# A change to a kernel

A Trainium2 kernel in Tile. Each change is traced through the code before it is run; then its result is given, and at the end why.

## The inputs

From the reference program:

~~~python
D_MODEL = 1024
BATCH = 1
SEQ = 128
DEPTH = 2
DEC_BATCH = 1
DEC_SEQ = 1024
PAST_LEN = 128
GRID_W = 64
POS_BASE = 10000.0
D_MIX = D_MODEL
W_GROUP = D_MIX // 4
N_DIR = 2
M_HEADS = 4
M_HD = W_GROUP // M_HEADS
M_CHUNK = 64
POOL_WINDOWS = (2, 4, 8, 16)
POOL_GC = W_GROUP // len(POOL_WINDOWS)
G_HEADS = 4
G_HD = W_GROUP // G_HEADS
G_CHUNK = 128
S_HEADS = 4
S_HD = W_GROUP // S_HEADS
S_GROUPS = 2
S_STATE = 128
S_CONV = 3
S_CHUNK = 64
D_FF = 2816
FFN_CONV = 3
ALPHA = (2 * DEPTH) ** 0.25
BETA = (8 * DEPTH) ** -0.25
LN_EPS = 1e-5
M_COLS = 4 * W_GROUP + 2 * N_DIR * M_HEADS
P_COLS = W_GROUP
G_COLS = 2 * W_GROUP
S_XBC = W_GROUP + 2 * S_GROUPS * S_STATE
S_COLS = W_GROUP + S_XBC + N_DIR * S_HEADS
D_IN = M_COLS + P_COLS + G_COLS + S_COLS
kernel_name = 'hybrid_mlstm_pool_gmlp_ssd_diffusion_step'
~~~

The reference program's inputs, by name, type and shape:

~~~text
x_prompt: float32 [1, 128, 1024]
x_sample: float32 [1, 1024, 1024]
state_mlstm_c: float32 [1, 2, 2, 4, 64, 64]
state_mlstm_n: float32 [1, 2, 2, 4, 64]
state_mlstm_m: float32 [1, 2, 2, 4]
state_ssd: float32 [1, 2, 2, 4, 64, 128]
c: float32 [1, 1024]
c_ctx: float32 [1024]
w_ada: float32 [2, 1024, 6144]
b_ada: float32 [2, 6144]
w_in: float32 [2, 1024, 2840]
b_igate: float32 [2, 2, 4]
b_fgate: float32 [2, 2, 4]
mlstm_norm_g: float32 [2, 256]
w_pool: float32 [2, 4, 64, 64]
pool_scale: float32 [2, 256]
w_spatial: float32 [2, 4, 128, 128]
b_spatial: float32 [2, 4, 128]
ssd_conv_w: float32 [2, 3, 768]
ssd_conv_b: float32 [2, 768]
ssd_dt_bias: float32 [2, 2, 4]
ssd_a_log: float32 [2, 2, 4]
ssd_d: float32 [2, 4]
ssd_norm_g: float32 [2, 256]
w_out: float32 [2, 1024, 1024]
ln1_g: float32 [2, 1024]
ln1_b: float32 [2, 1024]
ffn_w_up: float32 [2, 1024, 5632]
ffn_conv_w: float32 [2, 3, 5632]
ffn_conv_b: float32 [2, 5632]
ffn_w_down: float32 [2, 2816, 1024]
ln2_g: float32 [2, 1024]
ln2_b: float32 [2, 1024]
~~~

## The kernel

This version passes the check below. Parts that the changes do not touch are left out, as marked.

~~~python
import math
from contextlib import ExitStack
from itertools import chain
import concourse.bass as bass
import concourse.tile as tile
from concourse import mybir
from concourse._compat import with_exitstack
from concourse.masks import make_identity
F32 = mybir.dt.float32
F32R = mybir.dt.float32r
AF = mybir.ActivationFunctionType
ALU = mybir.AluOpType
ADD, SUB, MUL, MAX, MIN, POW = ALU.add, ALU.subtract, ALU.mult, ALU.max, ALU.min, ALU.pow
PS = bass.MemoryType.PSUM
P = 128
D = 1024
NL = 2
KD = D // P
NT = 9
CTX = 8
NCOL = 1160
NTOK = 1152
BLK = 386
HB = 290
HT = 2 * HB
AN = 1154
FF = 2816
NF = FF // P
EPS = 1e-5
WB = 4
ALPHA = (2 * NL) ** 0.25
NEG = -1e30
def hcol(i):
    return 2 + P * i if i < CTX else 1028
TOKP = (
# ... lines 36 to 39 left out
CONVP = (
# ... lines 41 to 45 left out
def kernel_body(ctx: ExitStack, tc: tile.TileContext, a, dump=None, layers=NL):
    nc = tc.nc
    V, S, G, T, Q = nc.vector, nc.scalar, nc.gpsimd, nc.tensor, nc.sync
    cp = ctx.enter_context(tc.tile_pool(name="const", bufs=1))
    hp = ctx.enter_context(tc.tile_pool(name="ht", bufs=1))
    wp = ctx.enter_context(tc.tile_pool(name="w", bufs=1))
    pp = ctx.enter_context(tc.tile_pool(name="psum", bufs=1, space=PS))
    def ps():
        return pp.tile([P, 512], F32, tag="ps", name="ps", bufs=5)
    def pf():
        return pp.tile([P, 512], F32, tag="pf", name="pf", bufs=3)
    def pool(name, side=None):
        return tc.tile_pool(name=name, bufs=1, side=side, reuse_waits="tile")
    pin = tc.keep_in_program_order
    xin = [tc.dram_tile([NTOK, D], F32, name=f"xin{l}") for l in range(layers)]
    xmid = [tc.dram_tile([NTOK, D], F32, name=f"xmid{l}") for l in range(layers)]
    gate_d = [tc.dram_tile([2, 2, D], F32, name=f"gate{l}") for l in range(layers)]
    rb_d = [tc.dram_tile([NT, 2, 2, 4, P], F32, name=f"rb{l}") for l in range(layers)]
    wc_d = [tc.dram_tile([2, 8, NT], F32, name=f"wc{l}") for l in range(layers)]
    ym_d = [tc.dram_tile([NT, P, 256], F32, name=f"ym{l}") for l in range(layers)]
    pl_d = [tc.dram_tile([P, 2, NTOK], F32, name=f"pl{l}") for l in range(layers)]
    gu_d = [tc.dram_tile([P, 2, NTOK], F32, name=f"gu{l}") for l in range(layers)]
    hs_d = [tc.dram_tile([P, KD, NCOL], F32, name=f"hs{l}") for l in range(layers)]
    act_d = [tc.dram_tile([NF, P, AN], F32, name=f"act{l}") for l in range(layers)]
    ident = cp.tile([P, P], F32, name="ident")
    make_identity(nc, ident)
    masks = cp.tile([P, 2, P], F32, name="masks")
    G.memset(masks, 0.0)
    G.affine_select(out=masks[:, 0, :], in_=masks[:, 0, :], compare_op=ALU.is_ge, fill=NEG,
                    base=0, pattern=[[1, P]], channel_multiplier=-1)
    G.affine_select(out=masks[:, 1, :], in_=masks[:, 1, :], compare_op=ALU.is_ge, fill=NEG,
                    base=0, pattern=[[-1, P]], channel_multiplier=1)
    pfac = cp.tile([P, 2, 7], F32, name="pfac")
    for m, rows in enumerate(((2, 4), (8, 16))):
        for hf, w in enumerate(rows):
            for j in range(1, w // 2):
                V.memset(pfac[64 * hf:64 * hf + 64, m, j - 1:j], w / (w - j))
    half = cp.tile([P, 4], F32, name="half")
    V.memset(half, -0.5)
    HH = hp.tile([P, KD, NCOL], F32R, name="HH")
    HL = hp.tile([P, KD, NCOL], F32R, name="HL")
    PADS = ((0, 2), (1026, 1028), (1156, 1160))
    def zero_pads():
        for h in (HH, HL):
            for c0, c1 in PADS:
                G.memset(h[:, :, c0:c1].bitcast(F32), 0.0)
    zero_pads()
    condw = cp.tile([P, 2 * KD + 30], F32, name="condw")
    G.memset(condw, 0.0)
    cond = condw[:, 0:2 * KD].rearrange("p (k c) -> p k c", c=2)
    pin(Q.dma_start(out=cond, in_=a["cond"]))
    S.activation(cond, cond, AF.Silu)
    pairs = cp.tile([P, 2], F32, name="pairs")
    V.tensor_reduce(pairs, ident.rearrange("p (q r) -> p r q", r=32)[:, 0:2, :], mybir.AxisListType.X, ADD)
    small = {}
    def load_small(l):
        small[l] = sp = cp.tile([P, 250], F32, name=f"pc{l}")
        pin(Q.dma_start(out=sp, in_=a["pcol"][l]))
        V.tensor_scalar(sp[:, 202 + 8:202 + 16], sp[:, 202 + 8:202 + 16], 1.0, None, ADD)
        V.tensor_scalar(sp[:, 202 + 32:202 + 40], sp[:, 202 + 32:202 + 40], 1.0, None, ADD)
        V.tensor_scalar(sp[:, 0:24], sp[:, 0:24], 0.5, None, MUL)
    MF = [cp.tile([P, 2, 4, KD], F32, name=f"mf{l}") for l in range(layers)]
    def wprep(src, n=D, pl=None, eng=G, bufs=None, hold=lambda b: b):
        bufs = bufs or (KD - WB if pl else WB)
        hi = (pl or wp).tile([P, D], F32R, tag="wh", name="wh", bufs=bufs)
        lo = (pl or wp).tile([P, D], F32R, tag="wl", name="wl", bufs=bufs)
        raw = wp.tile([P, D], F32, tag="wr", name="wr", bufs=2)[:, :n]
        hold(Q.dma_start(out=raw, in_=src))
        S.activation(hi[:, :n], raw, AF.Copy)
        eng.tensor_tensor(lo[:, :n], raw, hi.bitcast(F32)[:, :n], SUB)
        return hi, lo
    def mm(out, l, r, start, stop):
        T.matmul(out, l, r, start=start, stop=stop)
    def fm(out, w, c0, n, hold=None):
        wh, wl = w
        for k in range(KD):
            xh, xl = HH[:, k, c0:c0 + n], HL[:, k, c0:c0 + n]
            whk, wlk = wh[:, k * P:(k + 1) * P], wl[:, k * P:(k + 1) * P]
            b = T.matmul(out, whk, xh, start=k == 0, stop=False)
            if k == 0 and hold:
                hold(b)
            mm(out, whk, xl, False, False)
            mm(out, wlk, xh, False, k == KD - 1)
    def tm(out, i, slots, n, hold=None):
        c0 = hcol(i)
        for (wh, wl), k0, kn in slots:
            for q in range(kn):
                k = k0 + q
                xh, xl = HH[:, k, c0:c0 + P], HL[:, k, c0:c0 + P]
                b = T.matmul(out, xh, wh[:, q * n:(q + 1) * n], start=k == 0, stop=False)
                if k == 0 and hold:
                    hold(b)
                mm(out, xh, wl[:, q * n:(q + 1) * n], False, False)
                mm(out, xl, wh[:, q * n:(q + 1) * n], False, k == KD - 1)
    def bada(l, s):
        return small[l][:, 202 + 8 * s:202 + 8 * s + 8]
    SECT = {0: 0, 1: 1, 3: 2, 4: 3}
    def ada_pe(l, sects, tiles, row_tile):
        for s in sects:
            for hf in range(2):
# ... lines 146 to 171 left out
                else:
# ... lines 173 to 177 left out
                    Q.dma_start(out=gate_d[l][0 if s == 2 else 1, :, hf * 512:hf * 512 + 512], in_=brow)
    def rstd(out, var, scale=1.0):
        V.tensor_scalar(out, var, scale, EPS, MUL, ADD)
        G.tensor_tensor(out, out, half[:, 0:out.shape[-1]], POW)
    def stats(z, pl, bufs=2, rs=None):
        st = pl.tile([P, 2, 6], F32, tag="st", name="st", bufs=2)
        for h in range(2):
            V.bn_stats(st[:, h, :], z[:, h * 512:(h + 1) * 512])
        mv = pl.tile([P, 2], F32, tag="mv", name="mv", bufs=max(bufs, 3))
        V.bn_aggr(mv, st.rearrange("p a b -> p (a b)"))
        rs = pl.tile([P, 1], F32, tag="rs", name="rs", bufs=bufs) if rs is None else rs
        rstd(rs, mv[:, 1:2])
        nm = pl.tile([P, 1], F32, tag="nm", name="nm", bufs=bufs)
        V.tensor_scalar(nm, mv[:, 0:1], rs, -1.0, MUL, MUL)
        return rs, nm, mv[:, 0:1]
    def stats_s(z, pl):
        junk = pl.tile([P, D], F32, tag="junk", name="junk")
        sums = pl.tile([P, 2], F32, tag="mv", name="sums", bufs=3)
        S.activation(junk, z, AF.Copy, accum_out=sums[:, 0:1])
        V.tensor_scalar(sums[:, 0:1], sums[:, 0:1], -1.0 / D, None, MUL)
        S.activation(junk, z, AF.Square, bias=sums[:, 0:1], accum_out=sums[:, 1:2])
        rs = pl.tile([P, 1], F32, tag="rs", name="rs", bufs=2)
        rstd(rs, sums[:, 1:2], 1.0 / D)
        nm = pl.tile([P, 1], F32, tag="nm", name="nm", bufs=2)
        V.tensor_tensor(nm, sums[:, 0:1], rs, MUL)
        return rs, nm, sums[:, 0:1]
    def norm(out, z, rn):
        S.activation(out, z, AF.Identity, bias=rn[1], scale=rn[0])
    def to_ht(l, which, i, xh, pl, psf=None, both=False, dve=False, spill=None, hold=lambda b: b, eng=G):
# ... lines 207 to 209 left out
        for h in range(2):
            ks = slice(4 * h, 4 * h + 4)
            hf = pl.tile([P, 4, P], F32, tag="hf", name="hf", bufs=4 if both else 2)
# ... lines 213 to 229 left out
            eng.tensor_tensor(HL[:, ks, c0:c0 + P], hf, HH.bitcast(F32)[:, ks, c0:c0 + P], SUB)
    def load_ta(l, hold=lambda b: b):
        return [(wprep(a["wta"][l, :, k0 * 280:(k0 + kn) * 280], kn * 280, eng=V, hold=hold), k0, kn)
                for k0, kn in ((0, 3), (3, 3), (6, 2))]
    def view(t, shape):
        n = 1
        for s in shape[1:]:
            n *= s
        v = t[:, 0:n]
        ax = "abcd"[0:len(shape) - 1]
        if len(ax) > 1:
            v = v.rearrange(f"p ({' '.join(ax)}) -> p {' '.join(ax)}", **dict(zip(ax[1:], shape[2:])))
        return v
    def halves(t):
        return [t[:, 0:512], t[:, 512:D]]
    def open_layer(l):
        es = ExitStack()
        pl = es.enter_context(pool("gates", side="right"))
        rp = pl.tile([P, 548], F32, name="rp")
        pin(Q.dma_start(out=rp, in_=a["prow"][l].partition_broadcast(P)))
        bigs = lambda n: lambda shape, name: view(pl.tile([P, 2368], F32, tag=f"big{n}", name=name), shape)
        VX = bigs(0)([P, NT, 4, 65], "vx")
        V.memset(VX[:, :, :, 64:65], 1.0)
        GT = pl.tile([P, NT, 24], F32, name="gt")
        return es, rp, bigs, VX, GT
    def ta_tile(i, ta, rp, VX, GT, psf):
        p = psf()
        tm(p[:, 0:280], i, ta, 280)
        S.activation(VX[:, i, :, 0:64], p[:, 0:256].rearrange("p (h e) -> p h e", e=64), AF.Copy)
        V.tensor_tensor(GT[:, i, :], p[:, 256:280], rp[:, 0:24], ADD)
    lays, wqs = {}, {}
    dev = cp.tile([P, NT], F32, name="dev")
    with ExitStack() as es:
        lp = es.enter_context(pool("entry"))
        posr = lp.tile([16, 512], F32, name="posr")
        sel = lp.tile([16, D], F32, name="sel")
        posc = lp.tile([P, 512], F32, name="posc")
        pin(Q.dma_start(out=posr, in_=a["posr"]))
        pin(Q.dma_start(out=sel, in_=a["sel"]))
# ... lines 269 to 271 left out
        def enter(i):
            x = lp.tile([P, D], F32, tag="x", name="x", bufs=NT)
            pin(Q.dma_start(out=x, in_=a["x_sample"][i * P:(i + 1) * P, :] if i < CTX else a["x_prompt"]))
            if i < CTX:
                p = pf()
                T.matmul(p, sel[:, i * P:(i + 1) * P], posr, start=True, stop=True)
                G.tensor_tensor(x[:, 512:D], x[:, 512:D], posc, ADD)
                V.tensor_tensor(x[:, 0:512], x[:, 0:512], p, ADD)
            norm(x, x, stats(x, lp, rs=dev[:, i:i + 1]))
            xs.append(x)
        def section(s, hf):
            off = s * D + hf * 512
            p = ps()
            for k in range(0, KD, 2):
                raw = lp.tile([P, 2, 512], F32, tag="wa", name="wa", bufs=4)
# ... lines 287 to 291 left out
            rows = lp.tile([P, 2, 512], F32, tag="wa", name="wa", bufs=4)[:, 0]
# ... lines 293 to 298 left out
        def modulate(k):
            for i, n in ((0, 4), (4, 4), (8, 1)):
# ... lines 301 to 305 left out
                hf = lp.tile([P, 512], F32, tag="hf", name="hf", bufs=4)[:, 0:n * P]
# ... lines 307 to 313 left out
        def q_step(k):
            (wh, wl), ks = wqs[0][0], slice(k * P, (k + 1) * P)
            for j, p in enumerate(qb):
                c = slice(BLK * j, BLK * (j + 1))
                for n, (w, x) in enumerate(((wh, HH), (wh, HL), (wl, HH))):
                    mm(p[:, 0:BLK], w[:, ks], x[:, k, c], k + n == 0, k == KD - 1 and n == 2)
# ... lines 320 to 351 left out
        V.tensor_scalar(dev, dev, ALPHA, None, MUL)
        for l in range(1, layers):
            load_small(l)
    def layer(l):
        sp = small[l]
        for c0, c1 in PADS:
            pin(Q.dma_start(out=hs_d[l][:, :, c0:c1], in_=HH.bitcast(F32)[:, :, c0:c1]))
        es, rp, bigs, VX, GT = lays[l]
        mp = es.enter_context(pool("mix"))
        def big(slot, shape, name):
            if slot < 2:
                return bigs(slot)(shape, name)
            return view(mp.tile([P, 2368], F32, tag=f"big{slot}", name=name), shape)
        V.tensor_scalar(rp[:, 36:548], rp[:, 36:548], 0.5, None, MUL)
        S.activation(rp[:, 28:36], rp[:, 28:36], AF.Exp)
        V.tensor_scalar(rp[:, 28:36], rp[:, 28:36], -1.0, None, MUL)
        ng_m, ng_s, dsk, A8 = rp[:, 36:292], rp[:, 292:548], rp[:, 24:28], rp[:, 28:36]
        def ada_tile(q):
            if q % 2:
                return mp.tile([P, 1, 512], F32, tag="wa", name="wa", bufs=2)[:, 0]
            return mp.tile([P, 512], F32, tag="th", name="wa", bufs=2)
        ada = ada_pe(l, (2, 3, 4), ada_tile, lambda: ada_tile(1))
        def tick(n):
            for _ in range(n):
                next(ada, None)
        y = GT[:, :, 8:24]
        DT = mp.tile([P, NT, 16], F32, name="dt")
        GC = mp.tile([P, NT, 4, 2, 8], F32, name="gc")
        gx = big(4, [P, 10, 144], "gx")
        gs = gx[:, 5:10]
        gv = [gs[:, n, :].rearrange("p (a b) -> p a b", b=16) for n in range(5)]
        V.scalar_tensor_tensor(gv[0], y, -1.0, y, MUL, MAX)
        S.activation(gs[:, 0, :], gs[:, 0, :], AF.Exp, scale=-1.0)
        V.tensor_scalar(gs[:, 1, :], gs[:, 0, :], 2.0, None, ADD)
        V.reciprocal(gs[:, 1, :], gs[:, 1, :])
        z, z2, q = gs[:, 0, :], gs[:, 1, :], gs[:, 2, :]
        V.tensor_tensor(z, z, gs[:, 1, :], MUL)
        V.tensor_tensor(z2, z, z, MUL)
        V.tensor_scalar(q, z2, 1.0 / 17, None, MUL)
        for n in (15, 13, 11, 9, 7, 5, 3):
            V.scalar_tensor_tensor(q, q, 1.0 / n, z2, ADD, MUL)
        V.scalar_tensor_tensor(q, q, 1.0, z, ADD, MUL)
        V.tensor_scalar(gv[3], y, 0.0, None, MAX)
        V.tensor_scalar(gv[4], y, 0.0, None, MIN)
        V.scalar_tensor_tensor(DT, gv[2], 2.0, gv[3], MUL, ADD)
        XX = gx[:, 0:5].rearrange("p a b -> p (a b)").rearrange("p (a i c) -> p a i c", a=2, c=40)
        X1, X2 = XX[:, 0], XX[:, 1]
        G.memset(XX, 0.0)
        for d in range(2):
            o = 32 * d
            V.scalar_tensor_tensor(X1[:, :, o:o + 4], gv[2][:, :, 4 * d:4 * d + 4], -2.0,
                                   gv[4][:, :, 4 * d:4 * d + 4], MUL, ADD)
            V.tensor_tensor(X1[:, :, o + 4:o + 8], DT[:, :, 8 + 4 * d:12 + 4 * d],
                            A8[:, 4 * d:4 * d + 4].unsqueeze(1).to_broadcast([P, NT, 4]), MUL)
            V.tensor_copy(X2[:, :, o:o + 4], GT[:, :, 4 * d:4 * d + 4])
        R1 = big(3, [P, 2, NTOK], "r1")
        R2 = big(4, [P, 2, NTOK], "r2")
        R3 = big(5, [P, 2, NTOK], "r3")
        LFR, IGR, BR, MR, RR, RM = R1[:, 0, :], R1[:, 1, :], R2[:, 0, :], R2[:, 1, :], R3[:, 0, :], R3[:, 1, :]
        for x, r in ((X1, LFR), (X2, IGR)):
            for i0 in (0, 4, 8):
                p = ps()
                n = min(4, NT - i0)
                for i in range(i0, i0 + n):
                    T.transpose(p[0:40, (i - i0) * P:(i - i0 + 1) * P], x[:, i, :], ident)
                S.activation(r[0:40, i0 * P:(i0 + n) * P], p[0:40, 0:n * P], AF.Copy)
        G.memset(R2[0:40], 0.0)
        G.memset(RM[0:40], 1.0)
        RMv = RM.rearrange("p (i t) -> p i t", t=P)
        G.memset(RMv[0:8, :, 0:1], 0.0)
        G.memset(RMv[32:40, :, P - 1:P], 0.0)
        MM = mp.tile([40, 3, NT + 1], F32, tag="min", name="min_")
        MIN_, RL, WCR, MO = MM[:, 0, 0:NT], MM[:, 1, 0:NT], MM[:, 2, 0:NT], MM[:, 0:2, NT]
        G.memset(MM, 0.0)
        Q.dma_start(out=MIN_[0:4, 0:1], in_=a["sm_m"][l, 0])
        Q.dma_start(out=MIN_[32:36, 7:8], in_=a["sm_m"][l, 1])
        V.tensor_tensor_scan(BR[0:8, :], RM[0:8, :], LFR[0:8, :], 0.0, MUL, ADD)
        V.tensor_tensor_scan(BR[32:40, ::-1], RM[32:40, ::-1], LFR[32:40, ::-1], 0.0, MUL, ADD)
        V.tensor_tensor_scan(MR[0:4, 0:1024], LFR[0:4, 0:1024], IGR[0:4, 0:1024], MIN_[0:4, 0:1], ADD, MAX)
        V.tensor_tensor_scan(MR[32:36, 0:1024][:, ::-1], LFR[32:36, 0:1024][:, ::-1], IGR[32:36, 0:1024][:, ::-1],
                             MIN_[32:36, 7:8], ADD, MAX)
        V.tensor_tensor_scan(MR[0:4, 1024:NTOK], LFR[0:4, 1024:NTOK], IGR[0:4, 1024:NTOK], 0.0, ADD, MAX)
        V.tensor_tensor_scan(MR[32:36, 1024:NTOK][:, ::-1], LFR[32:36, 1024:NTOK][:, ::-1],
                             IGR[32:36, 1024:NTOK][:, ::-1], 0.0, ADD, MAX)
        tv = lambda r: r.rearrange("p (i t) -> p i t", t=P)
        V.tensor_copy(MIN_[0:4, 1:8], tv(MR)[0:4, 0:7, P - 1])
        V.tensor_copy(MIN_[32:36, 0:7], tv(MR)[32:36, 1:8, 0])
        V.tensor_tensor(RR[0:40], BR[0:40], MR[0:40], SUB)
        for ty in range(2):
            for d in range(2):
                o = 32 * d + 4 * ty
                Q.dma_start(out=rb_d[l][:, ty, d].rearrange("i h t -> h i t"), in_=tv(RR)[o:o + 4])
        V.tensor_copy(RL[0:8, :], tv(RR)[0:8, :, P - 1])
        V.tensor_copy(RL[32:40, :], tv(RR)[32:40, :, 0])
        V.tensor_tensor(IGR[0:40], IGR[0:40], BR[0:40], SUB)
        V.tensor_tensor(tv(LFR)[0:40], tv(RR)[0:40], MIN_.unsqueeze(2).to_broadcast([40, NT, P]), ADD)
        V.tensor_tensor(tv(BR)[0:40], tv(IGR)[0:40], RL.unsqueeze(2).to_broadcast([40, NT, P]), ADD)
        V.tensor_copy(MO[0:4, 0:1], MR[0:4, NTOK - 1:NTOK])
        V.tensor_copy(MO[32:36, 1:2], MR[32:36, 1024:1025])
        Q.dma_start(out=a["o_m"][l, 0], in_=MO[0:4, 0:1])
        Q.dma_start(out=a["o_m"][l, 1], in_=MO[32:36, 1:2])
        S.activation(LFR[0:40], LFR[0:40], AF.Exp)
        S.activation(BR[0:40], BR[0:40], AF.Exp)
        S.activation(MR[0:40], MR[0:40], AF.Exp, scale=-1.0)
        V.tensor_tensor(WCR, RL, MIN_, ADD)
        S.activation(WCR, WCR, AF.Exp)
        for d in range(2):
            Q.dma_start(out=wc_d[l][d], in_=WCR[32 * d:32 * d + 8, :])
        WCM = mp.tile([P, 2, 2, NT], F32, name="wcm")
        WCS = mp.tile([P, 2, 4, NT], F32, name="wcs")
        for d in range(2):
            for par in range(2):
                Q.dma_start(out=WCM[64 * par:64 * par + 64, d],
                            in_=wc_d[l][d, 0:4].rearrange("(a b) i -> b a i", b=2)[par].partition_broadcast(64))
            Q.dma_start(out=WCS[:, d], in_=wc_d[l][d, 4:8].partition_broadcast(P))
        for i0 in range(0, NT, 3):
            p = ps()
            for i in range(i0, i0 + 3):
                for n, r in enumerate((IGR, LFR, BR, MR)):
                    o = ((i - i0) * 4 + n) * 40
                    T.transpose(p[:, o:o + 40], r[0:40, i * P:(i + 1) * P], ident[0:40, 0:40])
            pv = p[:, 0:480].rearrange("p (n c) -> p n c", c=40)
            gcv = GC[:, i0:i0 + 3].rearrange("p i q d h -> p (i q) d h")
            V.tensor_copy(gcv[:, :, 0, :], pv[:, :, 0:8])
            V.tensor_copy(gcv[:, :, 1, :], pv[:, :, 32:40])
        if dump is not None:
            dump("gc", GC.rearrange("p a b c d -> p (a b c d)"))
            dump("dt", DT.rearrange("p a b -> p (a b)"))
        def fm_block(w, j, pieces, dst, scale=1.0):
            p = pf()
            fm(p[:, 0:BLK], w, BLK * j, BLK)
            for c0, c1, t0 in pieces:
                S.activation(dst[:, t0:t0 + c1 - c0], p[:, c0:c1], AF.Copy, scale=scale)
            tick(1)
        QT, KT = big(1, [P, 2, NTOK], "qt") if l else QT0, big(2, [P, 2, NTOK], "kt")
# ... lines 487 to 495 left out
        def tok(i):
            return slice(i * P, (i + 1) * P)
        def bc(ap, shape):
            return ap.to_broadcast(shape)
        def decay(i, ty, d):
            e = mp.tile([P, 4, P], F32, tag="e", name="e", bufs=3)
            Q.dma_start(out=e, in_=rb_d[l][i, ty, d].partition_broadcast(P))
            G.tensor_tensor(e, e, masks[:, d].unsqueeze(1).to_broadcast([P, 4, P]), ADD)
            for h in range(4):
                S.activation(e[:, h, :], e[:, h, :], AF.Exp, bias=GC[:, i, 0, d, 4 * ty + h:4 * ty + h + 1])
            return e
        def mlstm_a(MS):
            Q.dma_start(out=MS[:, 0, :, 0, :], in_=a["sm_c"][l, :, :, 0, :])
            Q.dma_start(out=MS[:, 7, :, 1, :], in_=a["sm_c"][l, :, :, 1, :])
            for i in range(NT):
                p = ps()
                for m in range(2):
                    T.transpose(p[:, m * P:(m + 1) * P], KT[:, m, tok(i)], ident)
                kt = mp.tile([P, 256], F32, tag="kt", name="kt", bufs=3)
                S.activation(kt, p[:, 0:256], AF.Copy)
                vw = mp.tile([P, 2, 4, 65], F32, tag="t2", name="vw", bufs=2)
                for d in range(2):
                    G.tensor_tensor(vw[:, d], VX[:, i],
                                    GC[:, i, 2, d, 0:4].unsqueeze(2).to_broadcast([P, 4, 65]), MUL)
                u = ps()
                uv = u[:, 0:260].rearrange("p (a d e) -> p a d e", a=2, d=2)
                for h in range(4):
                    o = 64 * (h % 2)
                    T.matmul(uv[o:o + 64, h // 2], kt[:, h * 64:(h + 1) * 64], vw[:, :, h, :], start=True, stop=True)
                if i == CTX:
                    co = mp.tile([P, 260], F32, tag="hn", name="co")
                    S.activation(co, u[:, 0:260], AF.Copy)
                    Q.dma_start(out=a["o_c"][l], in_=co)
                    yield
# ... lines 530 to 542 left out
        def mlstm_b(MS, i):
# ... lines 544 to 548 left out
            ns = mp.tile([P, 2, 4, 65], F32, tag="t2", name="ns", bufs=2)
# ... lines 550 to 575 left out
            rd = mp.tile([P, 2, 4], F32, tag="rd", name="rd", bufs=2)
# ... lines 577 to 579 left out
            hn = mp.tile([P, 2, 4, 64], F32, tag="hn", name="hn")
            G.tensor_tensor(hn, ns[:, :, :, 0:64], rd.unsqueeze(3).to_broadcast([P, 2, 4, 64]), MUL)
            hs = mp.tile([P, 256], F32, tag="hs", name="hs", bufs=2)
            V.tensor_tensor(hs, hn[:, 0].rearrange("p a b -> p (a b)"), hn[:, 1].rearrange("p a b -> p (a b)"), ADD)
            st = mp.tile([P, 4, 6], F32, tag="hst", name="hst", bufs=2)
            mv = mp.tile([P, 4, 2], F32, tag="hmv", name="hmv", bufs=2)
# ... lines 586 to 589 left out
            rs = mp.tile([P, 4], F32, tag="hrs", name="hrs", bufs=2)
# ... lines 591 to 612 left out
        def pooling():
            PL = big(4, [P, 2, 1176], "pl")
# ... lines 615 to 626 left out
            PB = big(5, [P, 2, N0], "pb")
# ... lines 628 to 650 left out
        def pool_mix():
            wpl = mp.tile([P, 2, P], F32, tag="wpl", name="wpl")
            Q.dma_start(out=wpl, in_=a["w_pool"][l])
            (PL, PB), = pooled
            for m in range(2):
                for s0, n, t0 in ((8, 512, 0), (520, 512, 512), (1040, P, 1024)):
                    p = pf()
                    T.matmul(p[:, 0:n], wpl[:, m, :], PL[:, m, s0:s0 + n], start=True, stop=True)
                    S.activation(PB[:, m, t0:t0 + n], p[:, 0:n], AF.Copy, scale=sp[:, 24 + m:25 + m])
                Q.dma_start(out=pl_d[l][:, m, :], in_=PB[:, m, 0:NTOK])
            yield
        def gmlp_u():
            for m in range(2):
                w = wprep(a["wfm"][l, 12 + m])
                for j, pieces in TOKP:
                    p = pf()
                    fm(p[:, 0:BLK], w, BLK * j, BLK)
                    g = mp.tile([P, BLK], F32, tag="t2", name="gu", bufs=2)
                    S.activation(g, p[:, 0:BLK], AF.Copy)
                    for c0, c1, t0 in pieces:
                        Q.dma_start(out=gu_d[l][:, m, t0:t0 + c1 - c0], in_=g[:, c0:c1])
                    yield
        def gmlp_v():
            wsp = mp.tile([P, 4, P], F32, name="wsp")
            Q.dma_start(out=wsp, in_=a["w_sp"][l])
            bsp = mp.tile([P, 2, P], F32, tag="wpl", name="bsp")
# ... lines 677 to 681 left out
            for i in range(NT + 1):
                if i < NT:
                    p = pf()
                    tm(p[:, 0:256], i, tg, 256)
                    st = mp.tile([P, 6], F32, tag="gst", name="gst", bufs=2)
                    mv = mp.tile([P, 2], F32, tag="gmv", name="gmv", bufs=2)
                    rs = mp.tile([P, 1], F32, tag="grs", name="grs", bufs=2)
# ... lines 689 to 691 left out
                    vn = mp.tile([P, 256], F32, tag="hs", name="vn", bufs=2)
                    V.tensor_scalar(vn, p[:, 0:256], mv[:, 0:1], rs, SUB, MUL)
                if prev is not None:
                    gu = mp.tile([P, 2, P], F32, tag="kt", name="gut", bufs=3)
# ... lines 696 to 701 left out
                    b = mp.tile([P, 2, P], F32, tag="kt", name="gb", bufs=3)
# ... lines 703 to 708 left out
        def run(g, n=1):
            for _ in range(n):
                next(g, None)
        def conv_bx():
            BT, XS = big(5, [P, 2, NTOK], "bt"), big(4, [P, 2, NTOK], "xs")
            ssd_in.extend((BT, XS))
            for m in range(2):
                yield from fm_conv(6 + m, 2 + m, BT[:, m, :])
            for m in range(2):
                yield from fm_conv(4 + m, m, XS[:, m, :])
# ... lines 719 to 721 left out
        MS = big(3, [P, 8, 2, 2, 65], "ms")
# ... lines 723 to 735 left out
        BT, XS = ssd_in
        CT = big(2, [P, 2, NTOK], "ct")
        WSD = mp.tile([P, NT, 2, 4], F32, name="wsd")
        DTS = DT[:, :, 8:16].rearrange("p i (d h) -> p i d h", d=2)
        V.tensor_tensor(WSD, GC[:, :, 2, :, 4:8], DTS, MUL)
        XT = big(3, [P, NT, 256], "xt")
        SS = [big(0, [P, 8, 256], "sf"), big(1, [P, 8, 256], "sb")]
        for d in range(2):
            Q.dma_start(out=SS[d][:, 7 * d, :], in_=a["s_ssd"][l, d])
        def ssd_s(i, bt, xw):
# ... lines 746 to 750 left out
            if i == CTX:
                so = mp.tile([P, 512], F32, tag="hn", name="so")
# ... lines 753 to 759 left out
        def ssd_a():
            prev = None
            for i in range(NT + 1):
                if i < NT:
# ... lines 764 to 767 left out
                    bt = mp.tile([P, 256], F32, tag="kt", name="btk", bufs=3)
                    S.activation(bt, p[:, 0:256], AF.Copy)
                    S.activation(XT[:, i, :], p[:, 256:512], AF.Copy)
                    xw = mp.tile([P, 2, 4, 64], F32, tag="t2", name="xw", bufs=2)
# ... lines 772 to 777 left out
            for i in range(7):
                for d, cur, nxt in ((0, i, i + 1), (1, 7 - i, 6 - i)):
                    t = mp.tile([P, 4, 64], F32, tag="hs", name="sst", bufs=2)
# ... lines 781 to 783 left out
        def pair(i):
            return YP[:, i % 4]
# ... lines 786 to 798 left out
        def ssd_y(i, e):
# ... lines 800 to 807 left out
            if i < CTX:
# ... lines 809 to 813 left out
                yi = mp.tile([P, 2, 4, 64], F32, tag="hn", name="yi")
# ... lines 815 to 818 left out
        def load_gates():
            return [(wprep(a["wto"][l, :, s * D:(s + 1) * D]), 2 * s, 2) for s in range(4)]
        def gate_mm(i, to):
            p = pf()
            tm(p, i, to, 512, pin)
            return p
        def gate_a(i, p):
            ym = pair(i)[:, 0]
            th = (mp.tile([P, 1, 512], F32, tag="wa", name="th", bufs=2)[:, 0] if i % 2 else
                  mp.tile([P, 512], F32, tag="th", name="th", bufs=2))
            Q.dma_start(out=ym, in_=ym_d[l][i])
            S.activation(th, p, AF.Tanh, scale=0.5)
            V.scalar_tensor_tensor(ym, th[:, 0:256], 1.0, ym, ADD, MUL)
            zz = th[:, 256:512]
            V.scalar_tensor_tensor(zz, zz, 1.0, p[:, 256:512], ADD, MUL)
            return zz
        def load_pg(i):
            pg = [mp.tile([P, 2, P], F32, tag=t, name="pg", bufs=n) for t, n in (("kt", 3), ("hs", 2))]
            Q.dma_start(out=pg[0], in_=pl_d[l][:, :, tok(i)])
            Q.dma_start(out=pg[1], in_=gu_d[l][:, :, tok(i)])
            return pg
        def gate_b(i, zz, pg):
# ... lines 841 to 843 left out
            ssq = mp.tile([P, 2], F32, tag="ssq", name="ssq", bufs=2)
# ... lines 845 to 847 left out
            rs = mp.tile([P, 2], F32, tag="srs", name="srs", bufs=2)
# ... lines 849 to 876 left out
        YP = big(4, [P, 4, 2, 256], "yp")
# ... lines 878 to 894 left out
        def row(pl, tag, src, bufs=1):
            t = pl.tile([P, D], F32, tag=tag, name=tag, bufs=bufs)
            Q.dma_start(out=t, in_=src.partition_broadcast(P))
            return t
# ... lines 899 to 904 left out
        def project(tiles):
            ps_ = [[ps(), ps()] for _ in tiles]
            for k in range(KD):
                for i, p in zip(tiles, ps_):
                    c0 = hcol(i)
                    (wh, wl), xh, xl = wo[k], HH[:, k, c0:c0 + P], HL[:, k, c0:c0 + P]
                    for x, w in ((xh, wh), (xh, wl), (xl, wh)):
                        for h in range(2):
                            mm(p[h], x, w[:, h * 512:(h + 1) * 512], k == 0 and w is wh and x is xh, k == KD - 1 and x is xl)
            return ps_
        def residual(i, p):
            g1 = g1l if i < CTX else g1c
            z = op.tile([P, D], F32, tag="z", name="z", bufs=3)
            x = op.tile([P, D], F32, tag="x", name="x", bufs=3)
            Q.dma_start(out=x, in_=xin[l][i * P:(i + 1) * P, :])
            for h in range(2):
                V.tensor_tensor(z[:, h * 512:(h + 1) * 512], p[h], g1[:, h * 512:(h + 1) * 512], MUL)
            V.scalar_tensor_tensor(z, x, ALPHA if l else dev[:, i:i + 1], z, MUL, ADD)
            return z, x, stats(z, op)
        def affine(i, z, x, rn):
            norm(x, z, rn)
            V.tensor_tensor(x, x, lng, MUL)
            (V if i >= 7 else G).tensor_tensor(x, x, lnb, ADD)
            Q.dma_start(out=xmid[l][i * P:(i + 1) * P, :], in_=x)
        NP = 2
        w0, u0 = {}, {}
        def row_tile(name="row"):
            return up_.tile([P, NCOL], F32, tag="row", name=name, bufs=6)
        def plain(f, j, hold=lambda b: b):
            if f not in w0:
                w0[f] = [wprep(a["wup"][l, f + NF * part], eng=V) for part in range(2)]
                u0[f] = row_tile("ug"), row_tile("uv")
            for part in range(2):
                p = pf()
                fm(p[:, 0:HB], w0[f][part], HB * j, HB)
                hold(S.activation(u0[f][part][:, HB * j:HB * (j + 1)], p[:, 0:HB], AF.Copy))
# ... lines 941 to 969 left out
        def hi_lo(hi, lo, src, eng=V):
            S.activation(hi, src, AF.Copy)
            eng.tensor_tensor(lo, src, hi.bitcast(F32), SUB)
        def tbuf(n, dt=F32R):
            return (up_ if n < 4 else tpl).tile([P, 2, HB], dt, tag=f"t{n}", name="tc", bufs=1)
        def sum_tile():
            return up_.tile([P, D], F32, tag="sw", name="sw")
        TC = {}
# ... lines 978 to 1005 left out
        def cw(f, part):
            m = f + NF * part
            return sp[:, 26 + 4 * m:30 + 4 * m]
# ... lines 1009 to 1024 left out
        def pieces(f, out):
            rg, rv = (wp.tile([P, D], F32, tag="wr", name="wr", bufs=2) for _ in range(2))
# ... lines 1027 to 1030 left out
            def put(src):
                n = len(out)
                if n % 2 == 0:
                    slots.append([wp.tile([P, D], F32R, tag=t, name=t, bufs=WB) for t in ("wh", "wl")])
                hi, lo = (x[:, h0 if n % 2 == 0 else h1] for x in slots[-1])
                hi_lo(hi, lo, src)
                out.append((hi, lo))
# ... lines 1038 to 1055 left out
        def product(out, w, xh, xl, first):
            wh, wl = w
            for k in range(4):
                ks = slice(k * P, (k + 1) * P)
                for n, (x, y) in enumerate(((wh, xh), (wh, xl), (wl, xh))):
                    T.matmul(out, x[:, ks], y[k], start=first and k + n == 0, stop=k == 3 and n == 2,
                             skip_group_check=not first)
        def seven(f, w, ug, uv):
            A, B, C, E = {}, {}, {}, {}
# ... lines 1065 to 1070 left out
            for n, (bank, x, first) in enumerate(steps):
# ... lines 1072 to 1075 left out
                for b in range(2):
                    o1, o2 = slice(HB * b, HB * (b + 1)), slice(HT + HB * b, HT + HB * (b + 1))
                    q = bank[b]
                    if n == 0:
                        s1[b] = up_.tile([P, HB], F32, tag="s1", name="s1", bufs=2)
                        S.activation(s1[b], q, AF.Copy)
                    elif n == 1:
                        s2[b] = up_.tile([P, HB], F32, tag="s2", name="s2", bufs=2)
# ... lines 1084 to 1120 left out
        def act_split(f, r):
            hi, lo = (x[:, f % 8, :] for x in (HH, HL))
            hi_lo(hi[:, 2:2 + AN], lo[:, 2:2 + AN], r, G if f % 2 else V)
            return hi, lo
        def wdn(f, pl=None):
            return wprep(a["wdn"][l, f * P:(f + 1) * P, :], pl=pl, eng=G if f % 2 else V, bufs=3 if pl else WB)
        def ahead():
            def load(f):
                rows.append(row_tile("ar")[:, 0:AN])
                Q.dma_start(out=rows[-1], in_=act_d[l][f])
# ... lines 1131 to 1166 left out
        ACC = cpool.tile([P, NT, D], F32, name="acc")
        rp = tes.enter_context(pool("ada"))
        def act_load(f):
            r = ap.tile([P, AN], F32, tag="row", name="ar", bufs=3)
            Q.dma_start(out=r, in_=act_d[l][f])
            return act_split(f, r)
        def down(fs_, acts, ws, i, mode, p=None, last=True):
            c0 = hcol(i)
            more, p = p is not None, p or [ps(), ps()]
# ... lines 1176 to 1192 left out
        def wide():
            return rp.tile([P, D], F32, tag="wa", name="wa", bufs=3)
        twin = []
        def ada_tile(q):
            if q % 2 == 0:
                twin[:] = halves(wide())
            return twin[q % 2]
# ... lines 1200 to 1202 left out
        def stage(gi):
            if gi < len(groups):
                pl = w2 if gi % 2 else None
                loaded[gi] = [act_load(f) for f in groups[gi]], [wdn(f, pl) for f in groups[gi]]
        for gi, fl in enumerate(groups):
# ... lines 1208 to 1216 left out
            if gi == len(groups) - 3:
# ... lines 1218 to 1220 left out
                for i in range(NT):
                    down(fl, at, ws, i, "add")
                    if i in (0, CTX):
                        g2 = rp.tile([P, D], F32, tag="g2", name="g2")
# ... lines 1225 to 1241 left out
            for i in range(NT + 3):
# ... lines 1243 to 1254 left out
                if 1 <= i <= NT:
                    g2 = g2l if i < NT else g2c
                    o = ACC[:, i - 1, :]
                    for h in range(2):
                        hs = slice(h * 512, (h + 1) * 512)
                        z = tp.tile([P, 512], F32, tag="zr", name="zr", bufs=2)
# ... lines 1261 to 1288 left out
def _layouts(x):
    import numpy as np
    L = NL
# ... lines 1292 to 1330 left out
    def enc(n):
        ang = np.arange(n, dtype=np.float32)[:, None] * fr[None, :]
        return np.concatenate([np.sin(ang), np.cos(ang)], -1).astype(np.float32)
# ... lines 1334 to 1336 left out
_OUTS = {
# ... lines 1338 to 1343 left out
def kernel(**inputs):
# ... lines 1345 to 1349 left out
    for name, v in _layouts(inputs).items():
        arrays[f"in_{name}"] = v
        args[name] = nc.dram_tensor(f"in_{name}", v.shape, mybir.dt.from_np(v.dtype), kind="ExternalInput").ap()
    for name, shape in _OUTS.items():
        args[name] = nc.dram_tensor(f"out_{name}", shape, F32, kind="ExternalOutput").ap()
# ... lines 1355 to 1358 left out
    L = NL
# ... lines 1360 to 1370 left out
~~~

## The check

Each version is built for the chip and then run in the instruction-level simulator with its race detector on. The run must end, and the outputs must be finite and agree with the reference within bounds. A version can fail by a data race, a semaphore race, a deadlock, NaN or inf, wrong values, a read of memory that it has not written, or a refusal by the build. The simulator fills memory that was never written with NaN and refuses most reads of bytes that still belong to an earlier tile. Tile gives a tile its slot at its first write; tiles of one tag take their slots in the order in which the code first writes them, while other ready work may be reordered; a deadlock over slots is found when the kernel is built. The race detector takes semaphore waits and drains, with what follows from them, as order. Queue order serves between TensorE's matmuls and transposes, except in the row-tile case below; on another engine it does not order a compute instruction's write after an earlier compute instruction's read, whatever the distance. It also counts as data races, when nothing orders them, two engines on one PSUM bank and 32-partition quadrant, reads included; two matmuls from different row tiles of one tiling mode into one bank and quadrant; and two Pool instructions in which different Q7 cores both read or both write the same 16 partitions, the cores being counted from each operand's start partition. A wait on an engine's compute instruction covers its earlier compute instructions. Most reads of SBUF or PSUM bytes last written under another tensor's name are refused, padding included.

## Change 1, to the kernel above

~~~diff
--- before.py
+++ after.py
@@ -60,8 +60,7 @@
     xin = [tc.dram_tile([NTOK, D], F32, name=f"xin{l}") for l in range(layers)]
     xmid = [tc.dram_tile([NTOK, D], F32, name=f"xmid{l}") for l in range(layers)]
     gate_d = [tc.dram_tile([2, 2, D], F32, name=f"gate{l}") for l in range(layers)]
-    rb_d = [tc.dram_tile([NT, 2, 2, 4, P], F32, name=f"rb{l}") for l in range(layers)]
-    wc_d = [tc.dram_tile([2, 8, NT], F32, name=f"wc{l}") for l in range(layers)]
+    rb_d = [tc.dram_tile([2, NT, 2, 4, P], F32, name=f"rb{l}") for l in range(layers)]
     ym_d = [tc.dram_tile([NT, P, 256], F32, name=f"ym{l}") for l in range(layers)]
     pl_d = [tc.dram_tile([P, 2, NTOK], F32, name=f"pl{l}") for l in range(layers)]
     gu_d = [tc.dram_tile([P, 2, NTOK], F32, name=f"gu{l}") for l in range(layers)]
@@ -377,8 +376,23 @@
         y = GT[:, :, 8:24]
         DT = mp.tile([P, NT, 16], F32, name="dt")
         GC = mp.tile([P, NT, 4, 2, 8], F32, name="gc")
-        gx = big(4, [P, 10, 144], "gx")
-        gs = gx[:, 5:10]
+        gx = big(4, [P, 2368], "gx")
+        gs = gx[:, 720:1440].rearrange("p (n c) -> p n c", c=144)
+        XF = gx[:, 0:288]
+        XX = XF.rearrange("p (x d i h) -> p x d i h", x=2, d=2, h=8)
+        NR = 8 * NT
+        ones, selT, mrow, sel8 = gx[:, 1440:1568], gx[0:40, 1568:1640], gx[0:NR, 1640:1649], gx[0:NR, 1656:1664]
+        neg, zc = gx[0:NR, 1664:1665], gx[0:NR, 1665:1666]
+        G.memset(ones, 1.0)
+        G.memset(zc, 0.0)
+        G.memset(XX[:, 1, :, :, 4:8], 0.0)
+        for o in (0, 32):
+            V.tensor_copy(selT[o:o + 8].rearrange("p (i h) -> p i h", h=8),
+                          ident[o:o + 8, o:o + 8].unsqueeze(1).to_broadcast([8, NT, 8]))
+        V.tensor_reduce(mrow, ident[0:NR, 0:NR].rearrange("p (i h) -> p i h", h=8), mybir.AxisListType.X, ADD)
+        V.tensor_reduce(sel8, ident[0:NR, 0:NR].rearrange("p (i h) -> p h i", h=8), mybir.AxisListType.X, ADD)
+        V.tensor_reduce(neg, sel8[:, 0:4], mybir.AxisListType.X, ADD)
+        V.tensor_scalar(neg, neg, -1.0, None, MUL)
         gv = [gs[:, n, :].rearrange("p (a b) -> p a b", b=16) for n in range(5)]
         V.scalar_tensor_tensor(gv[0], y, -1.0, y, MUL, MAX)
         S.activation(gs[:, 0, :], gs[:, 0, :], AF.Exp, scale=-1.0)
@@ -394,86 +408,78 @@
         V.tensor_scalar(gv[3], y, 0.0, None, MAX)
         V.tensor_scalar(gv[4], y, 0.0, None, MIN)
         V.scalar_tensor_tensor(DT, gv[2], 2.0, gv[3], MUL, ADD)
-        XX = gx[:, 0:5].rearrange("p a b -> p (a b)").rearrange("p (a i c) -> p a i c", a=2, c=40)
-        X1, X2 = XX[:, 0], XX[:, 1]
-        G.memset(XX, 0.0)
         for d in range(2):
-            o = 32 * d
-            V.scalar_tensor_tensor(X1[:, :, o:o + 4], gv[2][:, :, 4 * d:4 * d + 4], -2.0,
+            V.scalar_tensor_tensor(XX[:, 0, d, :, 0:4], gv[2][:, :, 4 * d:4 * d + 4], -2.0,
                                    gv[4][:, :, 4 * d:4 * d + 4], MUL, ADD)
-            V.tensor_tensor(X1[:, :, o + 4:o + 8], DT[:, :, 8 + 4 * d:12 + 4 * d],
+            V.tensor_tensor(XX[:, 0, d, :, 4:8], DT[:, :, 8 + 4 * d:12 + 4 * d],
                             A8[:, 4 * d:4 * d + 4].unsqueeze(1).to_broadcast([P, NT, 4]), MUL)
-            V.tensor_copy(X2[:, :, o:o + 4], GT[:, :, 4 * d:4 * d + 4])
-        R1 = big(3, [P, 2, NTOK], "r1")
-        R2 = big(4, [P, 2, NTOK], "r2")
-        R3 = big(5, [P, 2, NTOK], "r3")
-        LFR, IGR, BR, MR, RR, RM = R1[:, 0, :], R1[:, 1, :], R2[:, 0, :], R2[:, 1, :], R3[:, 0, :], R3[:, 1, :]
-        for x, r in ((X1, LFR), (X2, IGR)):
-            for i0 in (0, 4, 8):
-                p = ps()
-                n = min(4, NT - i0)
-                for i in range(i0, i0 + n):
-                    T.transpose(p[0:40, (i - i0) * P:(i - i0 + 1) * P], x[:, i, :], ident)
-                S.activation(r[0:40, i0 * P:(i0 + n) * P], p[0:40, 0:n * P], AF.Copy)
-        G.memset(R2[0:40], 0.0)
-        G.memset(RM[0:40], 1.0)
-        RMv = RM.rearrange("p (i t) -> p i t", t=P)
-        G.memset(RMv[0:8, :, 0:1], 0.0)
-        G.memset(RMv[32:40, :, P - 1:P], 0.0)
-        MM = mp.tile([40, 3, NT + 1], F32, tag="min", name="min_")
-        MIN_, RL, WCR, MO = MM[:, 0, 0:NT], MM[:, 1, 0:NT], MM[:, 2, 0:NT], MM[:, 0:2, NT]
+            V.tensor_copy(XX[:, 1, d, :, 0:4], GT[:, :, 4 * d:4 * d + 4])
+        RT = big(3, [P, 9, 256], "r")[0:NR]
+        two = lambda n: RT[:, n, :].rearrange("p (d t) -> p d t", d=2)
+        LF, IG, MX, RR, E1, E2, E3 = [two(n) for n in (0, 1, 4, 5, 6, 7, 8)]
+        BM = RT[:, 2:4, :].rearrange("p d (q t) -> p d q t", q=2)
+        p = ps()
+        for n in range(4):
+            T.transpose(p[0:NR, n * P:(n + 1) * P], XF[:, n * NR:(n + 1) * NR], ident)
+        S.activation(RT[:, 0:2].rearrange("p a t -> p (a t)"), p[0:NR], AF.Copy)
+        MM = mp.tile([P, 3, NT + 1], F32, tag="min", name="min_")
+        M8, mn, wc, junk = MM[0:40, 0, 0:NT], MM[0:NR, 1, 0:2], MM[0:NR, 1, 2:4], MM[0:NR, 2, 0:NT]
         G.memset(MM, 0.0)
-        Q.dma_start(out=MIN_[0:4, 0:1], in_=a["sm_m"][l, 0])
-        Q.dma_start(out=MIN_[32:36, 7:8], in_=a["sm_m"][l, 1])
-        V.tensor_tensor_scan(BR[0:8, :], RM[0:8, :], LFR[0:8, :], 0.0, MUL, ADD)
-        V.tensor_tensor_scan(BR[32:40, ::-1], RM[32:40, ::-1], LFR[32:40, ::-1], 0.0, MUL, ADD)
-        V.tensor_tensor_scan(MR[0:4, 0:1024], LFR[0:4, 0:1024], IGR[0:4, 0:1024], MIN_[0:4, 0:1], ADD, MAX)
-        V.tensor_tensor_scan(MR[32:36, 0:1024][:, ::-1], LFR[32:36, 0:1024][:, ::-1], IGR[32:36, 0:1024][:, ::-1],
-                             MIN_[32:36, 7:8], ADD, MAX)
-        V.tensor_tensor_scan(MR[0:4, 1024:NTOK], LFR[0:4, 1024:NTOK], IGR[0:4, 1024:NTOK], 0.0, ADD, MAX)
-        V.tensor_tensor_scan(MR[32:36, 1024:NTOK][:, ::-1], LFR[32:36, 1024:NTOK][:, ::-1],
-                             IGR[32:36, 1024:NTOK][:, ::-1], 0.0, ADD, MAX)
-        tv = lambda r: r.rearrange("p (i t) -> p i t", t=P)
-        V.tensor_copy(MIN_[0:4, 1:8], tv(MR)[0:4, 0:7, P - 1])
-        V.tensor_copy(MIN_[32:36, 0:7], tv(MR)[32:36, 1:8, 0])
-        V.tensor_tensor(RR[0:40], BR[0:40], MR[0:40], SUB)
-        for ty in range(2):
-            for d in range(2):
-                o = 32 * d + 4 * ty
-                Q.dma_start(out=rb_d[l][:, ty, d].rearrange("i h t -> h i t"), in_=tv(RR)[o:o + 4])
-        V.tensor_copy(RL[0:8, :], tv(RR)[0:8, :, P - 1])
-        V.tensor_copy(RL[32:40, :], tv(RR)[32:40, :, 0])
-        V.tensor_tensor(IGR[0:40], IGR[0:40], BR[0:40], SUB)
-        V.tensor_tensor(tv(LFR)[0:40], tv(RR)[0:40], MIN_.unsqueeze(2).to_broadcast([40, NT, P]), ADD)
-        V.tensor_tensor(tv(BR)[0:40], tv(IGR)[0:40], RL.unsqueeze(2).to_broadcast([40, NT, P]), ADD)
-        V.tensor_copy(MO[0:4, 0:1], MR[0:4, NTOK - 1:NTOK])
-        V.tensor_copy(MO[32:36, 1:2], MR[32:36, 1024:1025])
-        Q.dma_start(out=a["o_m"][l, 0], in_=MO[0:4, 0:1])
-        Q.dma_start(out=a["o_m"][l, 1], in_=MO[32:36, 1:2])
-        S.activation(LFR[0:40], LFR[0:40], AF.Exp)
-        S.activation(BR[0:40], BR[0:40], AF.Exp)
-        S.activation(MR[0:40], MR[0:40], AF.Exp, scale=-1.0)
-        V.tensor_tensor(WCR, RL, MIN_, ADD)
-        S.activation(WCR, WCR, AF.Exp)
+        Q.dma_start(out=M8[0:4, 0:1], in_=a["sm_m"][l, 0])
+        Q.dma_start(out=M8[32:36, 7:8], in_=a["sm_m"][l, 1])
+        last = (P - 1, 0)
+        rev = (lambda x: x, lambda x: x[:, ::-1])
         for d in range(2):
-            Q.dma_start(out=wc_d[l][d], in_=WCR[32 * d:32 * d + 8, :])
+            V.tensor_tensor_scan(rev[d](BM[:, d, 0]), rev[d](LF[:, d]), zc.to_broadcast([NR, P]), 0.0, ADD, ADD)
+            V.tensor_tensor_scan(rev[d](BM[:, d, 1]), rev[d](LF[:, d]), rev[d](IG[:, d]), NEG, ADD, MAX)
+        DQ = gx[0:NR, 1700:1736].rearrange("p (d q i) -> p d q i", d=2, q=2)
+        p = ps()
+        for d in range(2):
+            V.tensor_tensor(DQ[:, d], mrow.unsqueeze(1).to_broadcast([NR, 2, NT]),
+                            BM[:, d, :, last[d]].unsqueeze(2).to_broadcast([NR, 2, NT]), MUL)
+            T.matmul(p[32 * d:32 * d + 8, 0:2 * NT], sel8, DQ[:, d].rearrange("p q i -> p (q i)"), start=True, stop=True)
+        BT8 = gx[0:40, 1900:1900 + NT]
+        for o in (0, 32):
+            V.tensor_copy(BT8[o:o + 4], p[o:o + 4, 0:NT])
+        V.tensor_tensor_scan(M8[0:4, 1:8], BT8[0:4, 0:7], p[0:4, NT:NT + 7], M8[0:4, 0:1], ADD, MAX)
+        V.tensor_tensor_scan(M8[32:36, 0:7][:, ::-1], BT8[32:36, 1:8][:, ::-1], p[32:36, NT + 1:NT + 8][:, ::-1],
+                             M8[32:36, 7:8], ADD, MAX)
+        p = ps()
+        for d in range(2):
+            T.matmul(p[0:NR, 16 * d:16 * d + NT], selT[32 * d:32 * d + 8], M8[32 * d:32 * d + 8], start=True, stop=True)
+        for d in range(2):
+            V.scalar_tensor_tensor(junk, p[0:NR, 16 * d:16 * d + NT], 1.0, mrow, MUL, MUL, accum_out=mn[:, d:d + 1])
+            V.scalar_tensor_tensor(MX[:, d], BM[:, d, 0], mn[:, d:d + 1], BM[:, d, 1], ADD, MAX)
+        V.scalar_tensor_tensor(RR, MX, neg, BM[:, :, 0], MUL, ADD)
+        for d in range(2):
+            Q.dma_start(out=rb_d[l][d].rearrange("i y h t -> (i y h) t"), in_=RR[:, d])
+            Q.dma_start(out=a["o_m"][l, d], in_=MX[64:68, d, last[d]:last[d] + 1])
+        V.tensor_tensor(IG, IG, BM[:, :, 0], SUB)
+        for d in range(2):
+            rl = RR[:, d, last[d]:last[d] + 1]
+            S.activation(E1[:, d], RR[:, d], AF.Exp, bias=mn[:, d:d + 1])
+            S.activation(E2[:, d], IG[:, d], AF.Exp, bias=rl)
+            V.tensor_tensor(wc[:, d:d + 1], rl, mn[:, d:d + 1], ADD)
+        S.activation(E3, MX, AF.Exp, scale=neg)
+        S.activation(wc, wc, AF.Exp)
+        for d in range(2):
+            p = ps()
+            for n, r in enumerate((IG, E1, E2, E3)):
+                T.transpose(p[:, n * NR:(n + 1) * NR], r[:, d], ident[0:NR, 0:NR])
+            V.tensor_copy(GC[:, :, :, d, :].rearrange("p i q h -> p q i h"),
+                          p[:, 0:4 * NR].rearrange("p (q i h) -> p q i h", q=4, h=8))
         WCM = mp.tile([P, 2, 2, NT], F32, name="wcm")
         WCS = mp.tile([P, 2, 4, NT], F32, name="wcs")
+        WD = gx[0:NR, 1740:1884].rearrange("p (d c) -> p d c", d=2)
+        p = ps()
         for d in range(2):
-            for par in range(2):
-                Q.dma_start(out=WCM[64 * par:64 * par + 64, d],
-                            in_=wc_d[l][d, 0:4].rearrange("(a b) i -> b a i", b=2)[par].partition_broadcast(64))
-            Q.dma_start(out=WCS[:, d], in_=wc_d[l][d, 4:8].partition_broadcast(P))
-        for i0 in range(0, NT, 3):
-            p = ps()
-            for i in range(i0, i0 + 3):
-                for n, r in enumerate((IGR, LFR, BR, MR)):
-                    o = ((i - i0) * 4 + n) * 40
-                    T.transpose(p[:, o:o + 40], r[0:40, i * P:(i + 1) * P], ident[0:40, 0:40])
-            pv = p[:, 0:480].rearrange("p (n c) -> p n c", c=40)
-            gcv = GC[:, i0:i0 + 3].rearrange("p i q d h -> p (i q) d h")
-            V.tensor_copy(gcv[:, :, 0, :], pv[:, :, 0:8])
-            V.tensor_copy(gcv[:, :, 1, :], pv[:, :, 32:40])
+            V.tensor_scalar(WD[:, d], ident[0:NR, 0:NR], wc[:, d:d + 1], None, MUL)
+            T.matmul(p[:, d * NR:(d + 1) * NR], ones[0:NR], WD[:, d], start=True, stop=True)
+        pv = p[:, 0:2 * NR].rearrange("p (d i h) -> p d h i", d=2, h=8)
+        for par in range(2):
+            o = slice(64 * par, 64 * par + 64)
+            V.tensor_copy(WCM[o], pv[o, :, par:4:2])
+        V.tensor_copy(WCS, pv[:, :, 4:8])
         if dump is not None:
             dump("gc", GC.rearrange("p a b c d -> p (a b c d)"))
             dump("dt", DT.rearrange("p a b -> p (a b)"))
@@ -499,7 +505,7 @@
             return ap.to_broadcast(shape)
         def decay(i, ty, d):
             e = mp.tile([P, 4, P], F32, tag="e", name="e", bufs=3)
-            Q.dma_start(out=e, in_=rb_d[l][i, ty, d].partition_broadcast(P))
+            Q.dma_start(out=e, in_=rb_d[l][d, i, ty].partition_broadcast(P))
             G.tensor_tensor(e, e, masks[:, d].unsqueeze(1).to_broadcast([P, 4, P]), ADD)
             for h in range(4):
                 S.activation(e[:, h, :], e[:, h, :], AF.Exp, bias=GC[:, i, 0, d, 4 * ty + h:4 * ty + h + 1])
~~~

### Trace

**Step 1. Hunks.**
- Hunk 1: `rb_d` becomes [2, NT, 2, 4, P]; `wc_d` is removed.
- Hunk 2: `gx` (tag `big4`) becomes flat [P, 2368]. New views `XF`/`XX`, `ones`, `selT`, `mrow`, `sel8`, `neg`, `zc`, with `NR` = 72.
- Hunk 3: the scans move to rows (i h) in `RT` (tag `big3`). `MM` grows to 128 partitions. Five new uses of `ps()` replace the old ones, with selector matmuls. New writes go to `rb_d`, `o_m`, `GC`, `WCM`, `WCS`.
- Hunk 4: `decay` reads `rb_d[l][d, i, ty]`.

**Step 2. Columns of `gx`.** XF 0:288, gs 720:1440, ones 1440:1568, selT 1568:1640, mrow 1640:1649, sel8 1656:1664, neg 1664, zc 1665, DQ 1700:1736, WD 1740:1884, BT8 1900:1909. All are disjoint and below 2368. `RT` takes 9·256 = 2304 of 2368. `gx` now lives until the `WD` matmuls; no second `big4` tile is opened inside the block because R2 is gone, so the slot has no cycle here.

**Step 3. Writers before first reads.**
- XX is 2·2·9·8 = 288. x=0 is written at h 0:4 and 4:8 for both d. x=1 gets h 0:4 from `GT` and 4:8 from the memset. XF is fully covered.
- `selT` is written on partitions 0:8 and 32:40 and read only as `selT[32 * d:32 * d + 8]`.
- `G.memset(MM, 0.0)` covers `M8` rows 4:8 and 36:40, and column 8.
- `RT[:, 0:2]` comes from four transposes filling 512 columns on 72 partitions. BM (n=2,3) comes from four scans. MX, RR, E1, E2, E3 are each written before they are read.

No unwritten read is found.

**Step 4. Values.** Block n = 2x+d puts LF[:, d] in n = 0, 1 and IG[:, d] in n = 2, 3, matching `two(0)` and `two(1)`. The sum scan gives (LF + state) + 0 per tile, as the reset mask did. The local max scan starts at NEG, so m = max(B + m_in, local), which is `MX`. For rows with h<4, `neg` = -1 and RR = B - MX. For h≥4, `neg` = 0, RR = B and E3 = exp(0) = 1, matching the old zeroed MR. Row r = 8i+h equals (i y h) = 8i+4y+h', matching `rb_d[l][d, i, ty]`. `MX[64:68]` is tile 8, heads 0 to 3. These agree with the old code.

**Step 5. First selector matmuls.** `T.matmul(p[32 * d:32 * d + 8, 0:2 * NT], sel8, DQ[:, d]...)`. Both operands start at partition 0 with K = 72, so both trips use the same row position. The outputs are partitions 0:8 and 32:40, quadrants 0 and 1. These are different column tiles on disjoint quadrants, and queue order serves. Each `start=True` clears bits only in its own quadrant. The later scans read one PSUM input each, and their SBUF inputs start in the same quadrant (0, or 32). Forward: M8[i+1] = max(Btot[i] + M8[i], local[i]) for i = 0..6. Backward: M8[6] uses tile 7, and so on down to M8[0] from tile 1. Both are right.

**Step 6. Second selector matmuls.**
`p = ps()`, then for d in 0, 1:
`T.matmul(p[0:NR, 16 * d:16 * d + NT], selT[32 * d:32 * d + 8], M8[32 * d:32 * d + 8], start=True, stop=True)`.
- d = 0: operands on partitions 0:8, K = 8, M = 72. Output is partitions 0:72, columns 0:9.
- d = 1: operands on partitions 32:40, K = 8, M = 72. Output is partitions 0:72, columns 16:25.

The Trainium skill, "TensorE: Matmul & The Clock Gate", states that the row of the tile position comes from where the operands start in SBUF. The positions are therefore (0, 0) and (32, 0): two row tiles, with equal K and M and so one tiling mode. Both outputs lie in one [P, 512] tile, one bank, on quadrants 0, 1 and 2.

Do disjoint columns separate them? The Trainium skill, "PSUM — Partial Sum Buffer", states that different row tiles may not access one bank at the same time, that software must synchronise them, and that a different address in the same bank and quadrant still collides.

Does any wait order them? The two matmuls are adjacent on TensorE. The second reads `selT[32:40]`, written early on VectorE, and `M8[32:40]`, whose last writer is the backward scan. That scan depends on `BT8`, the previous `p` and the DMA, none of which follow the d = 0 matmul. The VectorE readers of this `p` sit in the next loop, after both matmuls are written, so none stands between them. Under Tile two TensorE instructions get queue order only, and the check does not accept queue order across row tiles. The pair is unordered on one bank and quadrant on every schedule: a data race.

**Step 7. Remaining PSUM users.** The first `p` is read by ScalarE only. The `GC` transposes all start at partition 0 with K = 72, in a fresh `ps()` per d, 288 columns. The `WD` matmuls use `ones[0:NR]` and `WD[:, d]`, both from partition 0, the same row tile, with columns 0:72 and 72:144 and no accumulation. `WCM[o]` takes heads `par:4:2`, that is head 2a+par, as the old rearrange did. All readers are VectorE. No second conflict arises.

**Step 8. Operand legality ahead of step 6.** Engine operands start at partitions 0, 32 or 64. `GC` as "p q i h" has three free dims, and so does its source. `RR` as (d t) and `BM[:, :, 0]` are 3-D views of equal shape [72, 2, 128]. `scale=neg` and `bias=rl` are [72, 1] SBUF pointers. The Trainium skill does not say whether a scan accepts the zero-step `zc.to_broadcast`, or whether `scalar_tensor_tensor` takes `accum_out`; a refusal there is possible but not shown by the code. The Pool memsets on `gx` all start at partition 0, so each core keeps its own partitions.

**Step 9. Removed waits.** The `wc_d` round trip and R2, R3 are gone. Uses of `WCM`, `WCS` and `GC` in `mlstm_a`, `mlstm_b` and `ssd_a` are partly left out; their shapes are unchanged.

**Step 10. Weighing.** Layouts and values trace as equal to the old code. A build refusal would come first but rests on nothing printed. The row-tile pair of step 6 is certain on every schedule and is reached in layer 0. The forecast is a data race on the PSUM bank of that `p`.

Verdict before the run: it fails with a data race (chance of passing: 7 in 100).

### Result

The version failed with a data race.

~~~text
PsumBankConflict: PSUM bank conflict (core 0): PE WRITE(ps_1019) and the earlier PE WRITE(ps_1019) both use PSUM bank 7, partitions 0-31, and nothing orders them: the earlier instruction is PE instruction #494 and engine PE is only synchronized with PE instructions through #488. PSUM collision: two Tensor Engine matmuls from different row tiles (stationary operands at SBUF partitions 0 and 32, tiling mode 32x128) write the same PSUM bank quadrant (partitions 0-71 and 0-71) without ordering. The PE array runs different row tiles of one tiling mode concurrently; on trn2 this is NRT error 1004 (PSUM_COLLISION) at 4 or more fp32 columns per matmul and silently wrong sums at 1-2 columns.
Prior Instruction I-1020 :  PE Matmult wait:S[DVE_49]>=165 out=[dt.float32@ps_1019_set:[[512, 72], [1, 9]]] in=[dt.float32@min__1002_set:[[30, 8], [1, 9]], dt.float32@gx_961_set+1568:[[2368, 8], [1, 72]]] start_tensor_calc=True stop_tensor_calc=True tile_size=(32, 128) tile_position=(0, 0)  update:S[PE_49]++1
Current Instruction I-1021 :  PE Matmult wait:S[DVE_49]>=166 out=[dt.float32@ps_1019_set+16:[[512, 72], [1, 9]]] in=[dt.float32@min__1002_set+960:[[30, 8], [1, 9]], dt.float32@gx_961_set+77344:[[2368, 8], [1, 72]]] start_tensor_calc=True stop_tensor_calc=True tile_size=(32, 128) tile_position=(32, 0)  update:S[PE_49]++1
~~~

## Trying a fix

Step 6 found this fault. I-1020 reads `selT` and `M8` from partition 0, I-1021 from partition 32 (offsets +1568 and +77344, +0 and +960), and both write `ps_1019` in bank 7. Each row tile needs its own PSUM tile.

~~~diff
--- before.py
+++ after.py
@@ -445,9 +445,9 @@
         V.tensor_tensor_scan(M8[32:36, 0:7][:, ::-1], BT8[32:36, 1:8][:, ::-1], p[32:36, NT + 1:NT + 8][:, ::-1],
                              M8[32:36, 7:8], ADD, MAX)
-        p = ps()
+        pm = [ps(), ps()]
         for d in range(2):
-            T.matmul(p[0:NR, 16 * d:16 * d + NT], selT[32 * d:32 * d + 8], M8[32 * d:32 * d + 8], start=True, stop=True)
+            T.matmul(pm[d][0:NR, 0:NT], selT[32 * d:32 * d + 8], M8[32 * d:32 * d + 8], start=True, stop=True)
         for d in range(2):
-            V.scalar_tensor_tensor(junk, p[0:NR, 16 * d:16 * d + NT], 1.0, mrow, MUL, MUL, accum_out=mn[:, d:d + 1])
+            V.scalar_tensor_tensor(junk, pm[d][0:NR, 0:NT], 1.0, mrow, MUL, MUL, accum_out=mn[:, d:d + 1])
             V.scalar_tensor_tensor(MX[:, d], BM[:, d, 0], mn[:, d:d + 1], BM[:, d, 1], ADD, MAX)
         V.scalar_tensor_tensor(RR, MX, neg, BM[:, :, 0], MUL, ADD)
~~~

Two live PSUM tiles never share a bank, so the two row tiles write apart and need no wait between them. One more of the five `ps` slots is taken; both are read and released by the next loop, so no slot cycle is seen. The other new matmuls and transposes start at partition 0. What remains is risk behind the first fault: the meaning of `accum_out` here, and a wrong value or race in later code that the stop hid. Chance of passing: 80 in 100.

The patched version passed the check.

The run confirms that separate PSUM tiles clear the report and that nothing behind it fails the check; the patched version was not run on a chip. The patch cures the fault: each row tile writes its own bank, with no order added. It gives up no part of the change, only one more `ps` slot. Putting each matmul directly before its reader in one shared loop would likely also serve, by ordering them through VectorE.

## Why change 1 failed

The deciding rule, from the Trainium skill, "PSUM — Partial Sum Buffer": matmuls from different row tiles of one tiling mode must not write one bank and quadrant unsynchronised. At 9 fp32 columns an overlap on a chip raises error 1004 (not run). Before the change these lines had no such pair: the tile-to-tile maxima were carried by VectorE scans and copies, and the transposes read `x[:, i, :]` or `r[0:40]`, all from partition 0, both directions in one operand.

The trace in hindsight. Step 6 decided it, and the run of the patched version bears it out. The doubts of step 8 are settled for the build and the simulator: the failing version built with `zc.to_broadcast([NR, P])` in the scan and `accum_out=mn[:, d:d + 1]`, and the patched version keeps both and passes. The value checks of steps 4, 5 and 7 cover lines that the patched version keeps unchanged, and its outputs agreed with the reference. Step 9 rested on left-out lines and claimed only unchanged shapes. The trace named no second fault, and the patched version showed none.

To carry over. When a change adds small-K matmuls whose operands are sliced at different start partitions (0, 32, 64, 96), check whether they write the same PSUM bank and quadrant. Disjoint columns and TensorE queue order do not separate different row tiles of one tiling mode; separate banks or quadrants, or a wait that orders the second matmul after the first, do.
